# A change to a kernel

A Trainium2 kernel in raw Bass. Each change is traced through the code before it is run; then its result is given, and at the end why.

## The inputs

From the reference program:

~~~python
D_MODEL = 1024
BATCH = 1
SEQ = 512
DEPTH = 2
D_FF = 2816
N_MOD = 9
SSD_INNER = 1024
SSD_HEADDIM = 64
SSD_HEADS = SSD_INNER // SSD_HEADDIM
SSD_GROUPS = 2
SSD_STATE = 128
SSD_CONV = 5
SSD_CHUNK = 128
CONV_CH = SSD_INNER + 2 * SSD_GROUPS * SSD_STATE
MLA_HEADS = 8
QK_NOPE = 128
QK_ROPE = 64
V_DIM = 128
Q_LORA = 512
KV_LORA = 256
ATTN_WIDTH = MLA_HEADS * V_DIM
Q_BLOCK = 128
ROPE_THETA = 10000.0
IN_SPLITS = (SSD_INNER, CONV_CH, 2 * SSD_HEADS, Q_LORA, KV_LORA + QK_ROPE)
IN_COLS = sum(IN_SPLITS)
MIX_WIDTH = SSD_INNER + ATTN_WIDTH
EPS = 1e-6
kernel_name = 'hybrid_ssd_mla_macaron_encoder'
~~~

The reference program's inputs, by name, type and shape:

~~~text
x: float32 [1, 512, 1024]
c: float32 [1, 1024]
positions: int32 [1, 512]
ada_w: float32 [2, 1024, 9216]
ada_b: float32 [2, 9216]
norm_g: float32 [2, 3, 1024]
ffn_w_gate: float32 [2, 2, 1024, 2816]
ffn_w_up: float32 [2, 2, 1024, 2816]
ffn_w_down: float32 [2, 2, 2816, 1024]
w_in: float32 [2, 1024, 3424]
conv_w: float32 [2, 5, 1536]
conv_b: float32 [2, 1536]
dt_bias: float32 [2, 2, 16]
a_log: float32 [2, 2, 16]
d_skip: float32 [2, 16]
ssd_norm_g: float32 [2, 1024]
q_norm_g: float32 [2, 512]
w_q_b: float32 [2, 512, 1536]
kv_norm_g: float32 [2, 256]
w_kv_b: float32 [2, 256, 2048]
attn_norm_g: float32 [2, 1024]
w_out: float32 [2, 2048, 1024]
final_norm_g: float32 [1024]
~~~

## The kernel

This version passes the check below. Parts that the changes do not touch are left out, as marked.

~~~python
from contextlib import ExitStack
import numpy as np
import concourse.bass as bass
from concourse import mybir
F32 = mybir.dt.float32
F32R = mybir.dt.float32r
I32 = mybir.dt.int32
ACT = mybir.ActivationFunctionType
ALU = mybir.AluOpType
AXX = mybir.AxisListType.X
P = 128
DEPTH = 2
SEQ = 512
DM = 1024
DFF = 2816
KC = DM // P
FC = DFF // P
TC = SEQ // P
HEADS = 16
HD = 64
GRP = 2
NST = 128
KSZ = 5
CCH = (DM + 2 * GRP * NST) // P
MH = 8
NOPE, ROPE, VD = 128, 64, 128
QL, KVL = 512, 256
QC, KVC = QL // P, KVL // P
EPS = 1e-6
SOFT = 4 * TC
ATT_SCALE = float(NOPE + ROPE) ** -0.5
THETA = 10000.0
ITEM = 8 * P
UP_ITEMS = 2 * FC
DN_PER = 3
DN_ITEMS = KC * DN_PER
MX_ITEMS = 1 + CCH + 8 + QC + KVC + 1 + KC + 2 * 5 + KC
FF_ITEMS = UP_ITEMS + DN_ITEMS
NI = 2 * FF_ITEMS + MX_ITEMS
assert NI % 2 == 0 and FF_ITEMS % 2 == 0
TR = [0, 1] + list(range(4, CCH))
I_DT, I_CONV, I_Z = 0, 1, 1 + CCH
I_QA = I_Z + 8
I_KV = I_QA + QC
I_KR = I_KV + KVC
I_OS = I_KR + 1
I_MLA = I_OS + KC
I_OA = I_MLA + 10
P_CW = 0
P_CB = P_CW + CCH * KSZ
P_NG = P_CB + CCH
P_SG = P_NG + 3 * KC
P_QG = P_SG + KC
P_KG = P_QG + QC
P_AG = P_KG + KVC
P_AB = P_AG + KC
P_DB = P_AB + 72
P_AL = P_DB + 2 * HEADS
P_DS = P_AL + 2 * HEADS
NPAR = P_DS + HEADS
DVE_STEPS = 179
ADA_Q = 24
PRO_ANGLES = 12
TWO_PI = 2 * np.pi
C1 = 6.28125
C2 = float(np.array([np.array([TWO_PI - C1], np.float32).view(np.int32)[0] & -4096], np.int32).view(np.float32)[0])
C3 = float(TWO_PI - C1 - C2)
ROUND = 1.5 * 2.0 ** 23
PI_IN = 3.1415925
class Signal:
    def __init__(self, sem, per, first=0):
        self.sem, self.per, self.first = sem, per, first
    def at(self, layer, n):
        return layer * self.per + (self.first + n)
class Chain:
    def __init__(self, eng, sig, layer):
        self.eng, self.sig, self.layer, self.n = eng, sig, layer, 0
    def __call__(self, ins):
        ins.then_inc(self.sig.sem, 1)
        self.n += 1
        self.eng.wait_ge(self.sig.sem, self.sig.at(self.layer, self.n))
def build_trunk(nc, xT, cT, pos, invf, consts, params, finalg, w_up, w_dn, w_mx, w_ada, out):
# ... lines 83 to 85 left out
    def at(name, shape, dt, off):
        return nc.alloc_sbuf_tensor_at(name, shape, dt, offset=off)
    def sb(name, shape, dt=F32):
        size = 4
        for d in shape[1:]:
            size *= d
        off = top[0]
        top[0] += -(-size // 32) * 32
        return at(name, shape, dt, off)
    x = sb("x_res", [P, KC, SEQ])
    H0 = top[0]
    hH = sb("h_hi", [P, KC, SEQ], F32R)
    hL = sb("h_lo", [P, KC, SEQ], F32R)
# ... lines 99 to 105 left out
    par = sb("par", [P, NPAR])
# ... lines 107 to 118 left out
    K = 1024
# ... lines 120 to 129 left out
    dec = at("decay", [P, 2, HEADS, P], F32, R0 + 46 * K)
    cbuf = at("conv_acc", [P, 2, SEQ], F32, R0 + 46 * K)
    xs = at("x_feat", [P, 2, SEQ], F32, R0 + 50 * K)
    xdt = at("x_dt", [P, 2, DM], F32, R0 + 62 * K)
    xw = at("x_w", [P, DM], F32, R0 + 70 * K)
    yb = at("y_buf", [P, DM], F32, R0 + 74 * K)
# ... lines 136 to 139 left out
    yt = at("y_feat", [P, 4, P], F32, R0 + 86 * K)
    small = at("ssd_small", [P, 8, P], F32, R0 + 88 * K)
    dtt, adt, sxr, sab, sp1, sp2, uu, sea = (small[:, i, :] for i in range(8))
# ... lines 143 to 146 left out
    cfm = at("c_feat", [P, GRP, SEQ], F32, A0 + 20 * K)
    csT = at("cs_rows", [HEADS, 2, SEQ], F32, R0 + 62 * K)
    dtf = at("dt_feat", [2 * HEADS, SEQ], F32, R0 + 62 * K)
    yt2 = at("y_part", [P, DM], F32, R0 + 94 * K + 512)
# ... lines 151 to 181 left out
    ps = ctx.enter_context(nc.psum_tensor("banks", [P, 8, SEQ], F32))
    cs_dram = nc.dram_tensor("cs_rows_dram", (2, HEADS, SEQ), F32, kind="Internal").ap()
    def sem(name, per=0, first=0):
        return Signal(ctx.enter_context(nc.semaphore(name)), per, first)
    go = sem("go")
    passed = {e: sem(f"passed_{e}") for e in ("gp", "dve", "pe")}
# ... lines 188 to 236 left out
    st_up = sem("state_done", 6)
    cb_mm = sem("cb_mm", 1)
    cb_ok = sem("cb_masked_done", 1)
    r_land = [sem(f"rows_land{d}", 16 * TC) for d in range(2)]
    d_dif = sem("dif_done", 2 * TC)
    d_ex = sem("decay_exp", 2 * TC)
    m_ok = sem("m_done", 2 * TC)
    skip_x = sem("skip_x_done", TC)
    x_dt = sem("x_dt_done", 2 * TC)
    yd_mm = sem("ydiag_mm", TC)
    y_raw = sem("y_gated", TC)
    y_sq = sem("y_sq", 2 * TC)
    y_ms = sem("y_ms", TC)
    y_rs = sem("y_rs", TC)
    y_nm = sem("y_normed", 2 * TC)
    y_tr = sem("y_transposed", 2 * TC)
    y_f = sem("y_feat_done", 2 * TC)
    y_hi = sem("y_hi_done", 2 * TC)
    y_lo = sem("y_lo_done", 2 * TC)
# ... lines 256 to 296 left out
    def rows(ap):
        return ap.rearrange("a p n -> p (a n)")
    def per_head(tile, d, c):
        col = (d * TC + c) * HEADS
        return tile[:, col:col + HEADS].unsqueeze(2).to_broadcast([P, HEADS, HD])
    def heads(t):
        return t.rearrange("p (h n) -> p h n", n=HD)
    @block.sync
    def _(sp):
        sp.dma_start(cin[:, :], cT).then_inc(c_land.sem, 16)
        sp.dma_start(cst[:, :, :], consts).then_inc(pos_land.sem, 16)
        def ada_piece(group, k, m, wait):
            sp.wait_ge(ada_done.sem, wait)
            sp.wait_ge(go.sem, 1)
            src = w_ada[bass.ds(group * ADA_Q + (k * 3 + m), 1), :, :]
            sp.dma_start(ada_in[:, m, :], rows(src)).then_inc(ada_land[m].sem, 16)
        for k in range(KC):
            for m in range(3):
                if k > 1:
                    sp.wait_ge(ada_done.sem, 3 + 3 * (k - 2) + m + 1)
                dst, land = (pro_in, pro_land) if k % 2 else (ada_in, ada_land)
                sp.dma_start(dst[:, m, :], w_ada[k * 3 + m, :, :]).then_inc(land[m].sem, 16)
            if k == 0:
                sp.dma_start(x[:, :, :], xT).then_inc(x_land.sem, 16)
            if k == 1:
                sp.dma_start(posi[:, :], pos.to_broadcast([P, SEQ])).then_inc(pos_land.sem, 16)
                sp.dma_start(invs[:, :], invf).then_inc(pos_land.sem, 16)
                sp.dma_start(fing[:, :], finalg).then_inc(pos_land.sem, 16)
        with sp.Fori(0, DEPTH) as l:
            sp.wait_ge(x_new.sem, x_new.at(l, 0))
            sp.wait_ge(go.sem, 1)
            sp.dma_start(par[:, :], rows(params[bass.ds(l, 1), :, :])).then_inc(par_land.sem, 16)
            def item(n, src):
                sp.wait_ge(w_lo.sem, w_lo.at(l, n - 1))
                sp.wait_ge(go.sem, 1)
                slot = n % 2 if isinstance(n, int) else item.slot
                sp.dma_start(raw[slot][:, :], rows(src)).then_inc(w_land[slot].sem, 16)
            def ffn(j, first):
                up = l * (2 * UP_ITEMS) + j * UP_ITEMS
                dn = l * (2 * DN_ITEMS) + j * DN_ITEMS
                def up_items(i):
                    for q in range(4):
                        item.slot = q % 2
                        item(i * 4 + (first + q), w_up[bass.ds(up + i * 4 + q, 1), :, :])
# ... lines 341 to 367 left out
    def _(gp):
        gp.sem_inc(go.sem, 1)
        gp.sem_inc(w_lo.sem, 2)
        gp.memset(acc[:, :, :], 0.0).then_inc(acc_zero.sem, 1)
        gp.wait_ge(x_land.sem, 16)
        gp.tensor_tensor(sqs[:, :], x[:, 0, :], x[:, 0, :], ALU.mult).then_inc(sq_add.sem, 2)
        for c in range(1, KC):
            gp.wait_ge(sq_add.sem, c + 1)
            gp.tensor_tensor(ms[:, :], x[:, c, :], x[:, c, :], ALU.mult).then_inc(x_sq.sem, 1)
            gp.wait_ge(x_sq.sem, c)
            gp.tensor_tensor(sqs[:, :], sqs[:, :], ms[:, :], ALU.add).then_inc(sq_add.sem, 1)
        with gp.Fori(0, DEPTH) as l:
            def lo(n, slot):
                gp.wait_ge(w_hi.sem, w_hi.at(l, n + 1))
                gp.tensor_tensor(wL[slot][:, :], raw[slot][:, :], wH[slot][:, :],
                                 ALU.subtract).then_inc(w_lo.sem, 1)
            def zero(n_mod, n_x):
                gp.wait_ge(mod_sum.sem, mod_sum.at(l, n_mod))
                if n_x is not None:
                    gp.wait_ge(x_new.sem, x_new.at(l, n_x))
                gp.sem_inc(passed["gp"].sem, 1)
                gp.memset(acc[:, :, :], 0.0).then_inc(acc_zero.sem, 1)
            def ffn(j, first):
                lo(first, 0)
# ... lines 392 to 408 left out
            with gp.Fori(1, (I_QA + 5) // 2) as i:
                for q in range(2):
                    lo(i * 2 + (f + q), q)
            def wait(sig, n):
                gp.wait_ge(sig.sem, sig.at(l, n))
            def skip(c):
                gain = par[:, P_DS:P_DS + HEADS].unsqueeze(2).to_broadcast([P, HEADS, HD])
                gp.tensor_tensor(heads(xw[:, :]), heads(xtok[:, c, :]), gain,
                                 ALU.mult).then_inc(skip_x.sem, 1)
            wait(st_mm, 6)
            skip(0)
            lo(f + I_QA + 5, (I_QA + 5) % 2)
            lo(f + I_QA + 6, (I_QA + 6) % 2)
            for c in range(1, TC):
                wait(yd_mm, c)
                skip(c)
                for d in range(2):
                    gp.tensor_tensor(heads(xdt[:, d, :]), heads(xtok[:, c, :]),
                                     per_head(dtt, d, c), ALU.mult).then_inc(x_dt.sem, 1)
                if c == 1:
                    lo(f + I_OS, I_OS % 2)
                    lo(f + I_OS + 1, (I_OS + 1) % 2)
            with gp.Fori(I_OS // 2 + 1, I_MLA // 2 + 3) as i:
                for q in range(2):
                    lo(i * 2 + (f + q), q)
            def square_heads(hg):
                for h in range(4 * hg, 4 * hg + 4):
                    wait(o_ev, h + 1)
                    first = asum if h == 0 else asq
                    gp.tensor_tensor(first[:, :], ofm[:, h, :], ofm[:, h, :],
                                     ALU.mult).then_inc(a_sq.sem, 1)
                    wait(a_sq, h + 1)
                    if h:
                        gp.tensor_tensor(asum[:, :], asum[:, :], asq[:, :],
                                         ALU.add).then_inc(a_add.sem, 1)
                        wait(a_add, h)
            lo(f + I_MLA + 6, 0)
# ... lines 446 to 449 left out
            gp.sem_inc(passed["gp"].sem, 1)
# ... lines 451 to 455 left out
    def _(act):
# ... lines 457 to 462 left out
        with act.Fori(0, DEPTH) as l:
            def wait(sig, n):
                act.wait_ge(sig.sem, sig.at(l, n))
            def hi(n, slot, nth):
                wait(w_land[slot], nth * 16)
                wait(w_used, n - 1)
                act.activation(wH[slot][:, :], raw[slot][:, :], ACT.Copy).then_inc(w_hi.sem, 1)
            def root(dst, src, inverse, n, done):
                wait(inverse, n)
                act.activation(dst, src, ACT.Sqrt).then_inc(done.sem, 1)
            def norm(n):
                root(rstd[:, :], ms[:, :], ms_done, n + 1, rstd_done)
                for c in range(KC):
                    wait(u_done, n * KC + c + 1)
                    act.activation(hH[:, c, :], sq[:, c, :], ACT.Identity,
                                   bias=mod[:, n, 0, c:c + 1]).then_inc(h_hi.sem, 1)
# ... lines 479 to 498 left out
            def ahead(n):
                while issued[0] <= n:
                    m = FF_ITEMS + issued[0]
                    hi(m, m % 2, m // 2 + 1)
                    issued[0] += 1
            def used(n):
                ahead(n + 1)
                wait(w_used, FF_ITEMS + n + 1)
# ... lines 507 to 510 left out
            for s in range(CCH + 2):
# ... lines 512 to 519 left out
                if s == 3:
                    wait(d_abs, 1)
                    act.activation(sab, sab, ACT.Exp, scale=-1.0).then_inc(d_exp.sem, 1)
                    act.activation(sea[:, 0:2 * HEADS], par[:, P_AL:P_AL + 2 * HEADS],
                                   ACT.Exp).then_inc(d_exp.sem, 1)
                if 1 <= s <= CCH:
                    c = s - 1
                    wait(conv, c + 1)
                    dst = bfm[:, c, :] if c < 2 else cfm[:, c - 2, :] if c < 4 else xs[:, c % 2, :]
                    act.activation(dst, cbuf[:, c % 2, :], ACT.Silu).then_inc(csilu.sem, 1)
                if s - 2 in TR:
                    c = s - 2
                    wait(trx, TR.index(c) + 1)
                    dst = (btok[:, :, c * P:(c + 1) * P] if c < 2
                           else xtok[:, :, (c - 4) * P:(c - 3) * P])
                    act.activation(dst, ps[:, 2 + c % 2, :].rearrange("p (t n) -> p t n", t=TC),
                                   ACT.Copy).then_inc(tev.sem, 1)
            ahead(I_Z + 1)
            wait(cs_cp, 1)
            for d in range(2):
                act.dma_start(cs_dram[d, :, :], csT[:, d, :]).then_inc(cs_out.sem, 16)
            act.activation(cs3[:, :, :], cs3[:, :, :], ACT.Exp).then_inc(cs_exp.sem, 1)
            wait(cs_out, 32)
            def load_rows(c):
                for d in range(2):
                    src = cs_dram[d:d + 1, :, c * P:(c + 1) * P].to_broadcast([P, HEADS, P])
                    act.dma_start(dec[:, d, :, :], src).then_inc(r_land[d].sem, 16)
            def decay_exp(c):
                for d in range(2):
                    wait(d_dif, 2 * c + d + 1)
                    act.activation(dec[:, d, :, :], dec[:, d, :, :], ACT.Exp).then_inc(d_ex.sem, 1)
            load_rows(0)
            for z in range(2):
                used(I_Z + 4 * z + 1)
                used(I_Z + 4 * z + 3)
                for t in range(TC):
                    act.activation(zs[:, t, z * SEQ:(z + 1) * SEQ], ps[:, 4 + t, :],
                                   ACT.Silu).then_inc(z_ev.sem, 1)
            decay_exp(0)
            for q in range(7):
                if q == 5:
                    ahead(I_QA + q + 1)
                    wait(yd_mm, 1)
                    load_rows(1)
                used(I_QA + q)
                act.activation(rawq[:, q, :], ps[:, 2 + q % 2, :], ACT.Copy).then_inc(q_ev.sem, 1)
            ahead(I_OS + 1)
            for c in range(TC):
                if 1 <= c < TC - 1:
                    wait(yd_mm, c + 1)
                    load_rows(c + 1)
                if c == TC - 2:
                    for q in range(6):
                        act.activation(lsq[:, q, :], rawq[:, q, :], ACT.Square
                                       ).then_inc(l_sq.sem, 1)
                wait(y_raw, c + 1)
                for g in range(GRP):
                    act.activation(yt2[:, g * SEQ:(g + 1) * SEQ], yb[:, g * SEQ:(g + 1) * SEQ],
                                   ACT.Square, accum_out=ssq[:, g:g + 1]).then_inc(y_sq.sem, 1)
                if c + 1 < TC:
                    decay_exp(c + 1)
                root(ssq[:, 4:6], ssq[:, 2:4], y_ms, c + 1, y_rs)
                if c == TC - 1:
                    root(rstd[:, :], ms[:, :], l_ms, 1, l_rs)
                    root(rstd2, ms2, l_ms, 2, l_rs)
                for b in range(2):
                    wait(y_f, 2 * c + b + 1)
                    act.activation(hH[:, 4 * b:4 * b + 4, c * P:(c + 1) * P], yt[:, :, :],
                                   ACT.Copy).then_inc(y_hi.sem, 1)
            def rope(r, src, dst, item):
                if r:
                    wait(rp_lo, r)
                act.activation(rt[0][:, :], src, ACT.Copy).then_inc(rp_in.sem, 1)
                ahead(item)
                wait(rp_out, r + 1)
                act.activation(dst, rt[0][:, :], ACT.Copy).then_inc(rp_hi.sem, 1)
            for c in range(6):
                if c % 2 == 0:
                    ahead(I_OS + 2 + c // 2)
                wait(l_u, c + 1)
                dst = qaH[:, c, :] if c < QC else ckH[:, c - QC, :]
                act.activation(dst, rawq[:, c, :], ACT.Copy).then_inc(l_hi.sem, 1)
            ahead(I_OS + 5)
            wait(l_lo, 6)
# ... lines 604 to 642 left out
            for c in range(MH):
                wait(a_u, c + 1)
                act.activation(hH[:, c, :], ofm[:, c, :], ACT.Copy).then_inc(a_hi.sem, 1)
            ahead(MX_ITEMS - 1)
            ffn(1, FF_ITEMS + MX_ITEMS)
# ... lines 648 to 650 left out
    def _(dve):
# ... lines 652 to 654 left out
        steps = [0]
        def pro(ins):
            ins.then_inc(p_step.sem, 1)
            steps[0] += 1
            dve.wait_ge(p_step.sem, steps[0])
        dve.wait_ge(csil_done.sem, 1)
        dve.wait_ge(acc_zero.sem, 1)
        def ada_piece(m, scalar, landed, own, piece=ada_in):
            for sig, n in (landed, own):
                dve.wait_ge(sig.sem, n)
            dve.scalar_tensor_tensor(acc[:, m, :], piece[:, m, :], scalar, acc[:, m, :],
                                     ALU.mult, ALU.add).then_inc(ada_done.sem, 1)
        for k in range(KC):
            for m in range(3):
# ... lines 669 to 688 left out
        with dve.Fori(0, DEPTH) as l:
            do = Chain(dve, v_step, l)
            def wait(sig, n):
                dve.wait_ge(sig.sem, sig.at(l, n))
            def modulation(g):
                wait(mod_sum, g + 1)
                flat = mod[:, g, :, :].rearrange("p a c -> p (a c)")
                do(dve.tensor_tensor(flat, ps[:, 7, 0:ADA_Q],
                                     par[:, P_AB + g * ADA_Q:P_AB + (g + 1) * ADA_Q], ALU.add))
                do(dve.scalar_tensor_tensor(mod[:, g, 1, :], mod[:, g, 1, :], 1.0,
                                            par[:, P_NG + g * KC:P_NG + (g + 1) * KC],
                                            ALU.add, ALU.mult))
                if g != 1:
                    do(dve.tensor_scalar(mod[:, g, 2, :], mod[:, g, 2, :], 0.5, None, ALU.mult))
            def mean(dst, bank, n, done):
                do(dve.tensor_scalar(dst, ps[:, bank, :], 1.0 / n, EPS, ALU.mult, ALU.add))
                dve.reciprocal(dst, dst).then_inc(done.sem, 1)
# ... lines 706 to 709 left out
                def lo(c):
                    wait(h_hi, n * KC + c + 1)
                    dve.scalar_tensor_tensor(hL[:, c, :], sq[:, c, :], mod[:, n, 0, c:c + 1],
                                             hH[:, c, :], ALU.add, ALU.subtract
                                             ).then_inc(h_lo.sem, 1)
# ... lines 715 to 720 left out
            def residual(d, gate, bank):
                dst = x[:, bass.ds(d, 1), :].rearrange("p a n -> p (a n)")
                dve.scalar_tensor_tensor(dst, ps[:, bank, :], gate, dst,
                                         ALU.mult, ALU.add).then_inc(x_new.sem, 1)
            def square(d, n, new):
                src = x[:, bass.ds(d, 1), :].rearrange("p a n -> p (a n)")
                wait(x_new, new)
                wait(sq_add, d + n * KC)
                dve.tensor_tensor(ms[:, :], src, src, ALU.mult).then_inc(sq_mul.sem, 1)
                wait(sq_mul, d + (n * KC + 1))
                dve.tensor_tensor(sqs[:, :], sqs[:, :], ms[:, :], ALU.add).then_inc(sq_add.sem, 1)
# ... lines 732 to 784 left out
            def halves(t):
                return t.rearrange("p (d t h) -> p d t h", d=2, t=TC)
            dtv, adv, xrv = halves(dtt), halves(adt), halves(sxr)
            def softplus_start():
                wait(dt_tr, 1)
                for d in range(2):
                    src = ps[:, 5, 0:P].rearrange("p (t d h) -> p d t h", d=2, t=TC)[:, d, :, :]
                    bias = par[:, P_DB + d * HEADS:P_DB + (d + 1) * HEADS]
                    do(dve.tensor_tensor(xrv[:, d, :, :], src,
                                         bias.unsqueeze(1).to_broadcast([P, TC, HEADS]), ALU.add))
                dve.scalar_tensor_tensor(sab, sxr, -1.0, sxr, ALU.mult, ALU.max).then_inc(d_abs.sem, 1)
            def softplus_end():
                wait(d_exp, 2)
# ... lines 798 to 814 left out
            for s in range(CCH):
                wait(cen, s + 1)
                for k in (0, 1, 3, 4):
# ... lines 818 to 823 left out
                    if k < 4:
                        do(ins)
                ins.then_inc(conv.sem, 1)
                if s == 2:
                    softplus_start()
# ... lines 829 to 836 left out
            for d in range(2):
                for g in range(GRP):
# ... lines 839 to 842 left out
                    if d + g < 2:
                        do(ins)
            ins.then_inc(cb_ok.sem, 1)
            wait(cs_exp, 1)
            to_end, vdec, cdec = (cs3[:, i, :] for i in range(3))
            do(dve.tensor_tensor(uu, dtt, to_end, ALU.mult))
            def weighted(d, c, n):
                if n:
                    wait(st_mm, n)
                dve.tensor_tensor(heads(xw[:, :]), heads(xtok[:, c, :]), per_head(uu, d, c),
                                  ALU.mult).then_inc(u_w.sem, 1)
            def bank2(b):
                return ps[:, b:b + 2, :].rearrange("p b n -> p (b n)")
            def add_state(dst, src, d, c, n):
                wait(st_mm, n + 1)
                if src is None:
                    dve.tensor_copy(dst, bank2(0)).then_inc(st_up.sem, 1)
                    return
                do(dve.tensor_tensor(heads(dst), heads(src), per_head(cdec, d, c), ALU.mult))
                dve.tensor_tensor(dst, dst, bank2(0), ALU.add).then_inc(st_up.sem, 1)
            for n, c in enumerate((3, 2, 1)):
                weighted(1, c, n)
                add_state(sbk[:, c - 1, :], sbk[:, c, :] if n else None, 1, c, n)
            def differences(c):
                for d in range(2):
                    wait(r_land[d], 16 * (c + 1))
                    col = (d * TC + c) * HEADS
                    at_s = sxr[:, col:col + HEADS].unsqueeze(2).to_broadcast([P, HEADS, P])
                    do(dve.tensor_tensor(dec[:, d, :, :], dec[:, d, :, :], at_s, ALU.subtract))
                    dve.tensor_scalar(dec[:, d, :, :], dec[:, d, :, :], 0.0, None,
                                      ALU.min).then_inc(d_dif.sem, 1)
            def masked(c, d):
                wait(d_ex, 2 * c + d + 1)
                view = dec[:, d, :, :].rearrange("p (g h) n -> p g h n", g=GRP)
                cb = cbm[:, d, c, :, :].unsqueeze(2).to_broadcast([P, GRP, HEADS // GRP, P])
                dve.tensor_tensor(view, view, cb, ALU.mult).then_inc(m_ok.sem, 1)
            differences(0)
            for d in range(2):
                dve.tensor_tensor(heads(xdt[:, d, :]), heads(xtok[:, 0, :]), per_head(dtt, d, 0),
                                  ALU.mult).then_inc(x_dt.sem, 1)
            weighted(0, 0, 3)
            for d in range(2):
                masked(0, d)
            for c in range(TC - 1):
                if c:
                    weighted(0, c, 3 + c)
                add_state(sf[c][:, :], sf[c - 1][:, :] if c else None, 0, c, 3 + c)
            for c in range(TC):
                wait(yd_mm, c + 1)
                part = bank2(0)
                for d in range(2):
                    if c == (TC - 1 if d else 0):
                        continue
                    do(dve.tensor_tensor(heads(yt2[:, :]), heads(bank2(2 + 2 * d)),
                                         per_head(vdec, d, c), ALU.mult))
                    do(dve.tensor_tensor(yb[:, :], yt2[:, :], part, ALU.add))
                    part = yb[:, :]
                dve.tensor_tensor(yb[:, :], yb[:, :], zs[:, c, :], ALU.mult).then_inc(y_raw.sem, 1)
                if c + 1 < TC:
                    differences(c + 1)
                wait(y_sq, 2 * c + 2)
                do(dve.tensor_scalar(ssq[:, 2:4], ssq[:, 0:2], 1.0 / SEQ, EPS, ALU.mult, ALU.add))
                dve.reciprocal(ssq[:, 2:4], ssq[:, 2:4]).then_inc(y_ms.sem, 1)
                if c + 1 < TC:
                    masked(c + 1, 0)
                else:
                    wait(l_sum, 1)
                    mean(ms[:, :], 4, QL, l_ms)
                    wait(l_sum, 2)
                    mean(ms2, 5, KVL, l_ms)
                wait(y_rs, c + 1)
                for g in range(GRP):
                    half = yb[:, g * SEQ:(g + 1) * SEQ]
                    dve.tensor_scalar(half, half, ssq[:, 4 + g:5 + g], None,
                                      ALU.mult).then_inc(y_nm.sem, 1)
                if c + 1 < TC:
                    masked(c + 1, 1)
                for b in range(2):
                    wait(y_tr, 2 * c + b + 1)
                    if 2 * c + b:
                        wait(y_lo, 2 * c + b)
                    gain = par[:, P_SG + 4 * b:P_SG + 4 * b + 4].unsqueeze(2).to_broadcast([P, 4, P])
                    dve.tensor_tensor(yt[:, :, :],
                                      ps[:, 6 + b, :].rearrange("p (k n) -> p k n", k=4), gain,
                                      ALU.mult).then_inc(y_f.sem, 1)
                    wait(y_hi, 2 * c + b + 1)
                    put = (slice(None), slice(4 * b, 4 * b + 4), slice(c * P, (c + 1) * P))
                    dve.tensor_tensor(hL[put], yt[:, :, :], hH[put],
                                      ALU.subtract).then_inc(y_lo.sem, 1)
            def mix_residual(first, d, bank):
                wait(w_used, f + first + d + 1)
                dve.scalar_tensor_tensor(x[:, d, :], ps[:, bank + d % 2, :], mod[:, 1, 2, d:d + 1],
                                         x[:, d, :], ALU.mult, ALU.add).then_inc(x_new.sem, 1)
            def scaled(src, gain, row, n, sig_u, sig_hi, sig_lo, dsts, count):
                def lo(c):
                    wait(sig_hi, c + 1)
                    h, lo_ = dsts(c)
                    dve.tensor_tensor(lo_, src[:, c, :], h, ALU.subtract).then_inc(sig_lo.sem, 1)
                for c in range(n, n + count):
                    dve.scalar_tensor_tensor(src[:, c, :], src[:, c, :], gain(c), row,
                                             ALU.mult, ALU.mult).then_inc(sig_u.sem, 1)
                    if c > n:
                        lo(c - 1)
                lo(n + count - 1)
            def rope(r, dstH, dstL):
                wait(rp_mm, r + 1)
                if r:
                    wait(rp_lo, r)
                do(dve.tensor_tensor(rt[1][:, :], ps[:, 2, :], sinT[:, :], ALU.mult))
                do(dve.tensor_tensor(rt[0][:, :], rt[0][:, :], cosT[:, :], ALU.mult))
                dve.tensor_tensor(rt[0][:, :], rt[0][:, :], rt[1][:, :],
                                  ALU.add).then_inc(rp_out.sem, 1)
                wait(rp_hi, r + 1)
                dve.tensor_tensor(dstL, rt[0][:, :], dstH, ALU.subtract).then_inc(rp_lo.sem, 1)
            for d in range(KC):
                mix_residual(I_OS, d, 6)
# ... lines 959 to 968 left out
            for hg in range(2):
                for h in range(4):
                    wait(k_hi, 4 * hg + h + 1)
                    dve.tensor_tensor(kL[:, h, :], ps[:, h, :], kH[:, h, :],
                                      ALU.subtract).then_inc(k_lo.sem, 1)
                for t in range(TC):
                    wait(v_hi, 4 * hg + t + 1)
                    dve.tensor_tensor(vL[:, t, :], ps[:, 4 + t, :], vH[:, t, :],
                                      ALU.subtract).then_inc(v_lo.sem, 1)
                for p in range(2):
                    rope(1 + 2 * hg + p, qrH[:, p, :], qrL[:, p, :])
                for h in range(4):
                    wait(qn_hi, 4 * hg + h + 1)
                    dve.tensor_tensor(qnL[:, h, :], ps[:, 3 + h, :], qnH[:, h, :],
                                      ALU.subtract).then_inc(qn_lo.sem, 1)
                for s in range(SOFT + 2):
                    n = SOFT * hg + s
# ... lines 986 to 1000 left out
                    if s >= 2:
# ... lines 1002 to 1005 left out
                        dve.tensor_tensor(ptL[put],
                                          ps[:, 6 + m % 2, :].rearrange("p (k n) -> p k n", k=TC),
                                          ptH[put], ALU.subtract).then_inc(p_lo.sem, 1)
            wait(a_sum, 1)
            mean(ms[:, :], 6, DM, a_ms)
# ... lines 1011 to 1020 left out
        dve.tensor_scalar(ms[:, :], ps[:, 6, :], 1.0 / DM, EPS,
                          ALU.mult, ALU.add).then_inc(p_step.sem, 1)
        dve.wait_ge(p_step.sem, PRO_ANGLES + 1)
        dve.reciprocal(ms[:, :], ms[:, :]).then_inc(f_ms.sem, 1)
# ... lines 1025 to 1029 left out
    def _(pe):
        pe.sem_inc(w_used.sem, 2)
        pe.wait_ge(pos_land.sem, 64)
        def three(dst, aH, aL, bH, bL, first, last):
            pe.matmul(dst, aH, bH, start=first, stop=False)
            pe.matmul(dst, aH, bL, start=False, stop=False)
            return pe.matmul(dst, aL, bH, start=False, stop=last)
        with pe.Fori(0, DEPTH) as l:
            def wait(sig, n):
                pe.wait_ge(sig.sem, sig.at(l, n))
            def mod_vectors(g):
                wait(ada_done, ADA_Q * g)
                for q in range(3 * KC):
                    m, c = divmod(q, KC)
                    last = pe.matmul(ps[:, 7, q:q + 1], acc[:, m, c * P:(c + 1) * P],
                                     ones[:, 0:1], start=True, stop=True)
                last.then_inc(mod_sum.sem, 1)
            def sum_squares(n):
                wait(sq_add, n * KC)
                pe.matmul(ps[:, 6, :], ones, sqs[:, :], start=True, stop=True
                          ).then_inc(n_sum.sem, 1)
            def blocks(dst, slot, n, rhsH, rhsL, k0=0, last=KC, width=P, off=0,
                       arrive=None):
                for b in range(n):
                    if arrive is not None:
                        wait(arrive[0], arrive[1] + b + 1)
                    w = slice(b * width + off, b * width + off + P)
                    k = k0 + b
                    end = three(dst, wH[slot][:, w], wL[slot][:, w], rhsH[:, k, :], rhsL[:, k, :],
                                k == 0, k == last - 1)
                return end
            def ffn(j, first):
# ... lines 1062 to 1065 left out
                with pe.Fori(0, FC // 2) as i:
                    for s in range(2):
                        for q in range(2):
# ... lines 1069 to 1071 left out
                            blocks(ps[:, 2 * q + s, :], q, KC, hH, hL,
                                   arrive=None if s or q else (h_lo, 2 * j * KC)).then_inc(w_used.sem, 1)
                if j == 0:
                    mod_vectors(1)
                pe.sem_inc(passed["pe"].sem, 1)
                with pe.Fori(0, KC // 2) as i:
                    for q in range(6):
# ... lines 1079 to 1082 left out
                        n = min(8, FC - 8 * part)
                        wait(ff_lo, FC * j + 8 * part + n)
                        blocks(ps[:, 4 + s, :], q % 2, n, ffH, ffL, 8 * part,
                               FC).then_inc(w_used.sem, 1)
            ffn(0, 0)
            f = FF_ITEMS
            def ready(n):
                wait(w_lo, f + n + 1)
                return n % 2
# ... lines 1092 to 1100 left out
            for s in range(CCH + 2):
                if s < CCH:
                    if s >= 2:
                        wait(conv, s - 1)
                    slot = ready(I_CONV + s)
                    blocks(ps[:, s % 2, :], slot, KC, hH, hL).then_inc(w_used.sem, 1)
                if s == 0:
                    wait(dt_cp, 1)
# ... lines 1109 to 1137 left out
            last.then_inc(cs_mm.sem, 1)
            wait(tev, len(TR))
            for g in range(GRP):
                for t in range(TC):
# ... lines 1142 to 1145 left out
            def state(c, n):
                wait(u_w, n + 1)
                for g in range(GRP):
                    last = pe.matmul(ps[:, g, :], btok[:, c, g * NST:(g + 1) * NST],
                                     xw[:, g * SEQ:(g + 1) * SEQ], start=True, stop=True)
                last.then_inc(st_mm.sem, 1)
# ... lines 1152 to 1164 left out
                    last.then_inc(w_used.sem, 1)
                    n = 4 * z + q - 2
                    if n in (0, 2, 4):
                        if n:
                            wait(st_up, n // 2)
                        state(3 - n // 2, n // 2)
            def off_diagonal(c):
                tok = slice(c * P, (c + 1) * P)
                if c:
                    wait(y_raw, c)
                for d in range(2):
                    if c == (TC - 1 if d else 0):
                        continue
                    src = sbk[:, c, :] if d else sf[c - 1][:, :]
                    for g in range(GRP):
                        pe.matmul(ps[:, 2 + 2 * d + g, :], cfm[:, g, tok],
                                  src[:, g * SEQ:(g + 1) * SEQ], start=True, stop=True)
                wait(skip_x, c + 1)
                for g in range(GRP):
                    pe.matmul(ps[:, g, :], ident, xw[:, g * SEQ:(g + 1) * SEQ],
                              start=True, stop=False)
            def diagonal(c):
                wait(x_dt, 2 * c + 2)
                wait(m_ok, 2 * c + 2)
                for h in range(HEADS):
                    g, col = divmod(h * HD, SEQ)
                    for d in range(2):
                        last = pe.matmul(ps[:, g, col:col + HD], dec[:, d, h, :],
                                         xdt[:, d, h * HD:(h + 1) * HD],
                                         start=False, stop=(h % 8 == 7 and d == 1))
                last.then_inc(yd_mm.sem, 1)
            def transposed(c):
                wait(y_nm, 2 * c + 2)
                if c:
                    wait(y_lo, 2 * c)
                for b in range(2):
                    for k in range(4):
                        col = (4 * b + k) * P
                        last = pe.transpose(ps[:, 6 + b, k * P:(k + 1) * P], yb[:, col:col + P],
                                            ident)
                    last.then_inc(y_tr.sem, 1)
            wait(cb_ok, 1)
            for q in range(7):
                if q >= 2:
                    wait(q_ev, q - 1)
                slot = ready(I_QA + q)
                blocks(ps[:, 2 + q % 2, :], slot, KC, hH, hL).then_inc(w_used.sem, 1)
                if q < 3:
                    wait(st_up, 3 + q)
                    state(q, 3 + q)
                if q == 4:
                    wait(st_up, 6)
                    wait(z_ev, 2 * TC)
                    off_diagonal(0)
                    diagonal(0)
            wait(q_ev, 7)
            for c in range(TC):
                if c + 1 < TC:
                    off_diagonal(c + 1)
                    transposed(c)
                    diagonal(c + 1)
                else:
                    for q in range(6):
                        wait(l_sq, q + 1)
                        bank, k, n = (4, q, QC) if q < QC else (5, q - QC, KVC)
                        last = pe.matmul(ps[:, bank, :], ones, lsq[:, q, :],
                                         start=(k == 0), stop=(k == n - 1))
                        if k == n - 1:
                            last.then_inc(l_sum.sem, 1)
                    transposed(c)
            def rotate(r):
                wait(rp_in, r + 1)
                pe.matmul(ps[:, 2, :], perm, rt[0][:, :], start=True, stop=True
                          ).then_inc(rp_mm.sem, 1)
            def out_half(first, new, bank, arrive=None):
                for d in range(KC):
                    wait(x_new, new + d - 1)
                    slot = ready(first + d)
                    blocks(ps[:, bank + d % 2, :], slot, KC, hH, hL,
                           arrive=None if d else arrive).then_inc(w_used.sem, 1)
                    if first == I_OS and d == 4:
                        rotate(0)
            wait(y_lo, 2 * TC)
            out_half(I_OS, KC, 6)
            wait(l_lo, 6)
            wait(rp_lo, 1)
            for hg in range(2):
# ... lines 1252 to 1289 left out
                for s in range(SOFT + 3):
                    n = SOFT * hg + s
                    if s < SOFT:
# ... lines 1293 to 1300 left out
                        three(bank, qrH[r, h // 2, tok], qrL[r, h // 2, tok], krH[r, :],
                              krL[r, :], False, True).then_inc(s_mm.sem, 1)
                    if s >= 3 and (s - 3) % TC == TC - 1:
                        h = (n - 3) // TC
# ... lines 1305 to 1321 left out
            wait(a_add, MH - 1)
            pe.matmul(ps[:, 6, :], ones, asum[:, :], start=True, stop=True).then_inc(a_sum.sem, 1)
            out_half(I_OA, 2 * KC, 4, (a_lo, 0))
            ffn(1, FF_ITEMS + MX_ITEMS)
        pe.wait_ge(sq_add.sem, sq_add.at(DEPTH, 0))
        pe.matmul(ps[:, 6, :], ones, sqs[:, :], start=True, stop=True).then_inc(f_sum.sem, 1)
def chunks(v, n):
    return np.swapaxes(v.reshape(v.shape[:-1] + (n, P)), -1, -2)
def blocks_of(w, cols):
    w = w[:, cols]
    return np.transpose(w.reshape(-1, P, w.shape[1]), (1, 0, 2)).reshape(P, -1)
def padded(a):
    out = np.zeros((P, ITEM), a.dtype)
    out[:, :a.shape[1]] = a
    return out
def up_items(g, u):
    out = []
    for f in range(FC):
        for w in (g, u):
            out.append(blocks_of(w, slice(f * P, (f + 1) * P)))
    return out
def down_items(w):
    out = []
    for d in range(KC):
        b = blocks_of(w, slice(d * P, (d + 1) * P))
        out += [padded(b[:, q * ITEM:(q + 1) * ITEM]) for q in range(DN_PER)]
    return out
# ... lines 1349 to 1380 left out
def kernel(**inputs):
# ... lines 1382 to 1394 left out
    def wide(v):
        return np.broadcast_to(v.reshape(1, -1), (P, v.size))
# ... lines 1397 to 1425 left out
    args = [nc.dram_tensor(n, v.shape, mybir.dt.from_np(v.dtype), kind="ExternalInput").ap()
            for n, v in arrays.items()]
    out = nc.dram_tensor("out", (P, KC, SEQ), F32, kind="ExternalOutput").ap()
# ... lines 1429 to 1433 left out
~~~

## The check

Each version is built for the chip and then run in the instruction-level simulator with its race detector on. The run must end, and the outputs must be finite and agree with the reference within bounds. A version can fail by a data race, a semaphore race, a deadlock, NaN or inf, wrong values, a read of memory that it has not written, or a refusal by the build. The simulator fills memory that was never written with NaN and refuses most reads of bytes that still belong to an earlier tile. The race detector takes semaphore waits and drains, with what follows from them, as order. Queue order serves between TensorE's matmuls and transposes, except in the row-tile case below; on another engine it does not order a compute instruction's write after an earlier compute instruction's read, whatever the distance. It also counts as data races, when nothing orders them, two engines on one PSUM bank and 32-partition quadrant, reads included; two matmuls from different row tiles of one tiling mode into one bank and quadrant; and two Pool instructions in which different Q7 cores both read or both write the same 16 partitions, the cores being counted from each operand's start partition. A wait on an engine's compute instruction covers its earlier compute instructions. Most reads of SBUF or PSUM bytes last written under another tensor's name are refused, padding included.

## Change 1, to the kernel above

~~~diff
--- before.py
+++ after.py
@@ -58,7 +58,7 @@
 P_AL = P_DB + 2 * HEADS
 P_DS = P_AL + 2 * HEADS
 NPAR = P_DS + HEADS
-DVE_STEPS = 179
+DVE_STEPS = 171
 ADA_Q = 24
 PRO_ANGLES = 12
 TWO_PI = 2 * np.pi
@@ -243,7 +243,10 @@
     m_ok = sem("m_done", 2 * TC)
     skip_x = sem("skip_x_done", TC)
     x_dt = sem("x_dt_done", 2 * TC)
-    yd_mm = sem("ydiag_mm", TC)
+    off_mm = sem("y_off_mm", TC)
+    off_rd = sem("y_off_read", TC)
+    yd_mm = sem("ydiag_mm", 2 * TC)
+    part_rd = sem("ydiag_read", TC)
     y_raw = sem("y_gated", TC)
     y_sq = sem("y_sq", 2 * TC)
     y_ms = sem("y_ms", TC)
@@ -415,12 +418,18 @@
                 gain = par[:, P_DS:P_DS + HEADS].unsqueeze(2).to_broadcast([P, HEADS, HD])
                 gp.tensor_tensor(heads(xw[:, :]), heads(xtok[:, c, :]), gain,
                                  ALU.mult).then_inc(skip_x.sem, 1)
+            def y_lo_part(c):
+                for b in range(2):
+                    wait(y_hi, 2 * c + b + 1)
+                    put = (slice(None), slice(4 * b, 4 * b + 4), slice(c * P, (c + 1) * P))
+                    gp.tensor_tensor(hL[put], yt[:, :, :], hH[put],
+                                     ALU.subtract).then_inc(y_lo.sem, 1)
             wait(st_mm, 6)
             skip(0)
             lo(f + I_QA + 5, (I_QA + 5) % 2)
             lo(f + I_QA + 6, (I_QA + 6) % 2)
             for c in range(1, TC):
-                wait(yd_mm, c)
+                wait(yd_mm, 2 * c)
                 skip(c)
                 for d in range(2):
                     gp.tensor_tensor(heads(xdt[:, d, :]), heads(xtok[:, c, :]),
@@ -428,6 +437,9 @@
                 if c == 1:
                     lo(f + I_OS, I_OS % 2)
                     lo(f + I_OS + 1, (I_OS + 1) % 2)
+                y_lo_part(c - 1)
+            y_lo_part(TC - 1)
+            gp.sem_inc(passed["gp"].sem, 1)
             with gp.Fori(I_OS // 2 + 1, I_MLA // 2 + 3) as i:
                 for q in range(2):
                     lo(i * 2 + (f + q), q)
@@ -542,12 +554,13 @@
             wait(cs_out, 32)
             def load_rows(c):
                 for d in range(2):
+                    if c:
+                        wait(yd_mm, 2 * c - 1 + d)
                     src = cs_dram[d:d + 1, :, c * P:(c + 1) * P].to_broadcast([P, HEADS, P])
                     act.dma_start(dec[:, d, :, :], src).then_inc(r_land[d].sem, 16)
-            def decay_exp(c):
-                for d in range(2):
-                    wait(d_dif, 2 * c + d + 1)
-                    act.activation(dec[:, d, :, :], dec[:, d, :, :], ACT.Exp).then_inc(d_ex.sem, 1)
+            def decay_exp(c, d):
+                wait(d_dif, 2 * c + d + 1)
+                act.activation(dec[:, d, :, :], dec[:, d, :, :], ACT.Exp).then_inc(d_ex.sem, 1)
             load_rows(0)
             for z in range(2):
                 used(I_Z + 4 * z + 1)
@@ -555,19 +568,20 @@
                 for t in range(TC):
                     act.activation(zs[:, t, z * SEQ:(z + 1) * SEQ], ps[:, 4 + t, :],
                                    ACT.Silu).then_inc(z_ev.sem, 1)
-            decay_exp(0)
+            for d in range(2):
+                decay_exp(0, d)
             for q in range(7):
                 if q == 5:
                     ahead(I_QA + q + 1)
-                    wait(yd_mm, 1)
                     load_rows(1)
                 used(I_QA + q)
                 act.activation(rawq[:, q, :], ps[:, 2 + q % 2, :], ACT.Copy).then_inc(q_ev.sem, 1)
             ahead(I_OS + 1)
             for c in range(TC):
-                if 1 <= c < TC - 1:
-                    wait(yd_mm, c + 1)
-                    load_rows(c + 1)
+                if c + 1 < TC:
+                    if c:
+                        load_rows(c + 1)
+                    decay_exp(c + 1, 0)
                 if c == TC - 2:
                     for q in range(6):
                         act.activation(lsq[:, q, :], rawq[:, q, :], ACT.Square
@@ -577,7 +591,7 @@
                     act.activation(yt2[:, g * SEQ:(g + 1) * SEQ], yb[:, g * SEQ:(g + 1) * SEQ],
                                    ACT.Square, accum_out=ssq[:, g:g + 1]).then_inc(y_sq.sem, 1)
                 if c + 1 < TC:
-                    decay_exp(c + 1)
+                    decay_exp(c + 1, 1)
                 root(ssq[:, 4:6], ssq[:, 2:4], y_ms, c + 1, y_rs)
                 if c == TC - 1:
                     root(rstd[:, :], ms[:, :], l_ms, 1, l_rs)
@@ -863,20 +877,20 @@
             for n, c in enumerate((3, 2, 1)):
                 weighted(1, c, n)
                 add_state(sbk[:, c - 1, :], sbk[:, c, :] if n else None, 1, c, n)
-            def differences(c):
-                for d in range(2):
-                    wait(r_land[d], 16 * (c + 1))
-                    col = (d * TC + c) * HEADS
-                    at_s = sxr[:, col:col + HEADS].unsqueeze(2).to_broadcast([P, HEADS, P])
-                    do(dve.tensor_tensor(dec[:, d, :, :], dec[:, d, :, :], at_s, ALU.subtract))
-                    dve.tensor_scalar(dec[:, d, :, :], dec[:, d, :, :], 0.0, None,
-                                      ALU.min).then_inc(d_dif.sem, 1)
+            def differences(c, d):
+                wait(r_land[d], 16 * (c + 1))
+                col = (d * TC + c) * HEADS
+                at_s = sxr[:, col:col + HEADS].unsqueeze(2).to_broadcast([P, HEADS, P])
+                do(dve.tensor_tensor(dec[:, d, :, :], dec[:, d, :, :], at_s, ALU.subtract))
+                dve.tensor_scalar(dec[:, d, :, :], dec[:, d, :, :], 0.0, None,
+                                  ALU.min).then_inc(d_dif.sem, 1)
             def masked(c, d):
                 wait(d_ex, 2 * c + d + 1)
                 view = dec[:, d, :, :].rearrange("p (g h) n -> p g h n", g=GRP)
                 cb = cbm[:, d, c, :, :].unsqueeze(2).to_broadcast([P, GRP, HEADS // GRP, P])
                 dve.tensor_tensor(view, view, cb, ALU.mult).then_inc(m_ok.sem, 1)
-            differences(0)
+            for d in range(2):
+                differences(0, d)
             for d in range(2):
                 dve.tensor_tensor(heads(xdt[:, d, :]), heads(xtok[:, 0, :]), per_head(dtt, d, 0),
                                   ALU.mult).then_inc(x_dt.sem, 1)
@@ -887,25 +901,41 @@
                 if c:
                     weighted(0, c, 3 + c)
                 add_state(sf[c][:, :], sf[c - 1][:, :] if c else None, 0, c, 3 + c)
+            def off_parts(c):
+                wait(off_mm, c + 1)
+                if c:
+                    wait(y_tr, 2 * c)
+                dirs = [d for d in range(2) if c != (TC - 1 if d else 0)]
+                for d, dst in zip(dirs, (yt2, yb)):
+                    ins = dve.tensor_tensor(heads(dst[:, :]), heads(bank2(2 + 2 * d)),
+                                            per_head(vdec, d, c), ALU.mult)
+                    if len(dirs) == 2:
+                        do(ins)
+                if len(dirs) == 2:
+                    ins = dve.tensor_tensor(yt2[:, :], yt2[:, :], yb[:, :], ALU.add)
+                ins.then_inc(off_rd.sem, 1)
+                wait(off_rd, c + 1)
+            def y_features(c, b):
+                wait(y_tr, 2 * c + b + 1)
+                if 2 * c + b:
+                    wait(y_lo, 2 * c + b)
+                gain = par[:, P_SG + 4 * b:P_SG + 4 * b + 4].unsqueeze(2).to_broadcast([P, 4, P])
+                dve.tensor_tensor(yt[:, :, :], ps[:, 6 + b, :].rearrange("p (k n) -> p k n", k=4),
+                                  gain, ALU.mult).then_inc(y_f.sem, 1)
+            differences(1, 0)
             for c in range(TC):
-                wait(yd_mm, c + 1)
-                part = bank2(0)
-                for d in range(2):
-                    if c == (TC - 1 if d else 0):
-                        continue
-                    do(dve.tensor_tensor(heads(yt2[:, :]), heads(bank2(2 + 2 * d)),
-                                         per_head(vdec, d, c), ALU.mult))
-                    do(dve.tensor_tensor(yb[:, :], yt2[:, :], part, ALU.add))
-                    part = yb[:, :]
+                off_parts(c)
+                wait(yd_mm, 2 * c + 2)
+                dve.tensor_tensor(yb[:, :], bank2(0), yt2[:, :], ALU.add).then_inc(part_rd.sem, 1)
+                wait(part_rd, c + 1)
                 dve.tensor_tensor(yb[:, :], yb[:, :], zs[:, c, :], ALU.mult).then_inc(y_raw.sem, 1)
                 if c + 1 < TC:
-                    differences(c + 1)
+                    masked(c + 1, 0)
+                    differences(c + 1, 1)
                 wait(y_sq, 2 * c + 2)
                 do(dve.tensor_scalar(ssq[:, 2:4], ssq[:, 0:2], 1.0 / SEQ, EPS, ALU.mult, ALU.add))
                 dve.reciprocal(ssq[:, 2:4], ssq[:, 2:4]).then_inc(y_ms.sem, 1)
-                if c + 1 < TC:
-                    masked(c + 1, 0)
-                else:
+                if c + 1 == TC:
                     wait(l_sum, 1)
                     mean(ms[:, :], 4, QL, l_ms)
                     wait(l_sum, 2)
@@ -917,18 +947,10 @@
                                       ALU.mult).then_inc(y_nm.sem, 1)
                 if c + 1 < TC:
                     masked(c + 1, 1)
-                for b in range(2):
-                    wait(y_tr, 2 * c + b + 1)
-                    if 2 * c + b:
-                        wait(y_lo, 2 * c + b)
-                    gain = par[:, P_SG + 4 * b:P_SG + 4 * b + 4].unsqueeze(2).to_broadcast([P, 4, P])
-                    dve.tensor_tensor(yt[:, :, :],
-                                      ps[:, 6 + b, :].rearrange("p (k n) -> p k n", k=4), gain,
-                                      ALU.mult).then_inc(y_f.sem, 1)
-                    wait(y_hi, 2 * c + b + 1)
-                    put = (slice(None), slice(4 * b, 4 * b + 4), slice(c * P, (c + 1) * P))
-                    dve.tensor_tensor(hL[put], yt[:, :, :], hH[put],
-                                      ALU.subtract).then_inc(y_lo.sem, 1)
+                y_features(c, 0)
+                if c + 2 < TC:
+                    differences(c + 2, 0)
+                y_features(c, 1)
             def mix_residual(first, d, bank):
                 wait(w_used, f + first + d + 1)
                 dve.scalar_tensor_tensor(x[:, d, :], ps[:, bank + d % 2, :], mod[:, 1, 2, d:d + 1],
@@ -1171,32 +1193,34 @@
             def off_diagonal(c):
                 tok = slice(c * P, (c + 1) * P)
                 if c:
-                    wait(y_raw, c)
+                    wait(off_rd, c)
                 for d in range(2):
                     if c == (TC - 1 if d else 0):
                         continue
                     src = sbk[:, c, :] if d else sf[c - 1][:, :]
                     for g in range(GRP):
-                        pe.matmul(ps[:, 2 + 2 * d + g, :], cfm[:, g, tok],
-                                  src[:, g * SEQ:(g + 1) * SEQ], start=True, stop=True)
+                        last = pe.matmul(ps[:, 2 + 2 * d + g, :], cfm[:, g, tok],
+                                         src[:, g * SEQ:(g + 1) * SEQ], start=True, stop=True)
+                last.then_inc(off_mm.sem, 1)
+                if c:
+                    wait(part_rd, c)
                 wait(skip_x, c + 1)
                 for g in range(GRP):
                     pe.matmul(ps[:, g, :], ident, xw[:, g * SEQ:(g + 1) * SEQ],
                               start=True, stop=False)
-            def diagonal(c):
-                wait(x_dt, 2 * c + 2)
-                wait(m_ok, 2 * c + 2)
+            def diagonal(c, d):
+                wait(x_dt, 2 * c + d + 1)
+                wait(m_ok, 2 * c + d + 1)
                 for h in range(HEADS):
                     g, col = divmod(h * HD, SEQ)
-                    for d in range(2):
-                        last = pe.matmul(ps[:, g, col:col + HD], dec[:, d, h, :],
-                                         xdt[:, d, h * HD:(h + 1) * HD],
-                                         start=False, stop=(h % 8 == 7 and d == 1))
+                    last = pe.matmul(ps[:, g, col:col + HD], dec[:, d, h, :],
+                                     xdt[:, d, h * HD:(h + 1) * HD],
+                                     start=False, stop=(h % 8 == 7 and d == 1))
                 last.then_inc(yd_mm.sem, 1)
             def transposed(c):
                 wait(y_nm, 2 * c + 2)
                 if c:
-                    wait(y_lo, 2 * c)
+                    wait(y_f, 2 * c)
                 for b in range(2):
                     for k in range(4):
                         col = (4 * b + k) * P
@@ -1216,13 +1240,15 @@
                     wait(st_up, 6)
                     wait(z_ev, 2 * TC)
                     off_diagonal(0)
-                    diagonal(0)
+                    diagonal(0, 0)
+                    diagonal(0, 1)
             wait(q_ev, 7)
             for c in range(TC):
                 if c + 1 < TC:
                     off_diagonal(c + 1)
+                    diagonal(c + 1, 0)
                     transposed(c)
-                    diagonal(c + 1)
+                    diagonal(c + 1, 1)
                 else:
                     for q in range(6):
                         wait(l_sq, q + 1)
~~~

### Trace

**Step 1, the diff in order.**
- `DVE_STEPS` goes from 179 to 171.
- New semaphores `off_mm` and `off_rd` (per TC) and `part_rd` (per TC). `yd_mm` becomes 2*TC per layer.
- Pool: `y_lo_part(c)` is new. It reads `yt` and `hH`, writes `hL` and increments `y_lo`. The wait on `yd_mm` becomes 2c, and a `passed["gp"]` increment is added before the Fori.
- ScalarE: `load_rows` waits on `yd_mm` per direction. `decay_exp` takes a direction, and `decay_exp(c + 1, 0)` moves to the head of the trip.
- VectorE: `differences(c, d)` is per direction. `off_parts` reads banks 2-5 into `yt2`/`yb`. `part_rd` marks the read of banks 0-1. `y_features` has no `hL` write, and `differences(c + 2, 0)` sits between its two calls.
- TensorE: `off_diagonal` waits on `off_rd` and `part_rd`, `diagonal(c, d)` is split by direction, and `transposed` waits on `y_f` instead of `y_lo`.

**Step 2, the step constant.** The old loop had two `do` calls per direction for 1+2+2+1 = 6 directions, so 12. In `off_parts`, c=0 and c=3 have one direction and no `do`; c=1 and c=2 have two each, so 4. `differences` is still called 8 times with one `do` each: (0,0), (0,1), (1,0), three of (c+1,1), and (2,0), (3,0). The change is -8, and 179 - 8 = 171. The constant agrees.

**Step 3, order of the counters.** `d_dif` is raised in the order (0,0)=1, (0,1)=2, (1,0)=3, (1,1)=4, (2,0)=5, (2,1)=6, (3,0)=7, (3,1)=8. `decay_exp` waits for `2 * c + d + 1`, which matches. `m_ok` and `d_ex` follow the same order. `yd_mm` is 1, 2 for c=0 and 3, 4 for c=1, so `wait(yd_mm, 2 * c)` on Pool at c=1 means both directions of chunk 0.

**Step 4, the first rows.** ScalarE at q=5 runs `load_rows(1)`: d=0 waits `yd_mm` 1, d=1 waits `yd_mm` 2. TensorE runs `diagonal(0, 0)` and `diagonal(0, 1)` after q=4, whose waits (`st_up` 6, `z_ev` 8, `skip_x` 1, `m_ok` 1 and 2, `x_dt` 1 and 2) are met by VectorE, ScalarE and Pool work placed ahead. VectorE has meanwhile stopped in `differences(1, 0)` on `r_land[0]` at 32. TensorE needs nothing later from VectorE to reach `yd_mm` 2, so this opens. Can the DMA overwrite `dec` while it is read? The last reader of `dec[:, 0]` is `diagonal(0, 0)`, closed by `yd_mm` 1.

**Step 5, VectorE and TensorE at chunk 0.** `off_parts(0)` waits `off_mm` 1 and reads banks 4 and 5 into `yt2`, raising `off_rd` to 1. VectorE then waits `yd_mm` 2, reads banks 0 and 1 and raises `part_rd` to 1. TensorE in `off_diagonal(1)` waits `off_rd` 1 before writing banks 2-5, and `part_rd` 1 before writing banks 0 and 1. ScalarE's reads of banks 2 and 3 are closed by `wait(q_ev, 7)`. No engine pair meets in one bank here. The add takes one PSUM input, `bank2(0)`, beside the SBUF `yt2`, within the Trainium skill's PSUM page rule of at most one tensor input from PSUM.

**Step 6, TensorE `diagonal(1, 0)`.** It waits `x_dt` 3 and `m_ok` 3. Pool at c=1 passes `yd_mm` 2, writes `xw` and both `xdt` halves, and `x_dt` becomes 4. `masked(1, 0)` waits `d_ex` 3, from ScalarE's `decay_exp(1, 0)`, which waits only `d_dif` 3, already raised. So `yd_mm` becomes 3. The `xw` and `xdt` overwrites are behind `yd_mm` 2.

**Step 7, the rest of chunk 0 up to the transposes.** VectorE raises `y_raw` 1, then does `masked(1, 0)` and `differences(1, 1)` (`r_land[1]` at 32, landed). ScalarE raises `y_sq` 2 and runs `decay_exp(1, 1)`. VectorE raises `y_ms`, ScalarE `y_rs`, VectorE `y_nm` 2 and then `masked(1, 1)`. TensorE `transposed(0)` raises `y_tr` to 2, and `diagonal(1, 1)` can follow, giving `yd_mm` 4. VectorE `y_features(0, 0)` waits `y_tr` 1 and raises `y_f` to 1.

**Step 8, who loads chunk 2?** After `y_features(0, 0)` VectorE runs `differences(2, 0)`, since `c + 2 < TC` holds at c=0. Its first line is `wait(r_land[d], 16 * (c + 1))`, so `r_land[0]` must reach 48. Loads so far are `load_rows(0)` and `load_rows(1)`, giving 32. The next 16 comes from `load_rows(2)`, issued on ScalarE by `if c: load_rows(c + 1)` at the head of trip c=1.

**Step 9, can ScalarE reach trip c=1?** At the tail of its trip c=0 stands `for b in range(2): wait(y_f, 2 * c + b + 1)`. For b=0 it waits 1, which is met, and `y_hi` becomes 1. For b=1 it waits `y_f` 2. The only increment of `y_f` is in `y_features`, and the second one is `y_features(0, 1)`, which VectorE issues after `differences(2, 0)`. VectorE waits for `r_land[0]` 48 from ScalarE's trip 1, while ScalarE waits for `y_f` 2 from behind that wait. The PSUM page calls both queues strict FIFO, and each wait stands in its own engine's program ahead of the needed instruction, so neither side can pass the other.

**Step 10, can another source break the cycle?** The printed calls of `load_rows` are for 0, 1, and c+1 at c=1 and 2. The row semaphore is per direction, so direction 1 cannot fill it. The layer offset is 0 in the first layer, so no leftover count helps. The cycle is independent of timing.

**Step 11, the other places.** Pool's `y_lo_part(0)` gets b=0 done (`y_hi` 1, `y_lo` 1) and then stops on `y_hi` 2. The write of `hL` follows `y_hi` 1, hence `y_tr` and TensorE's projections, which closes the old reads of `hL`. The overwrite of `yt` by `y_features(0, 1)` would be closed by `wait(y_lo, 1)`. TensorE continues to `off_diagonal(2)` and stops on `off_rd` 2. No printed line waits on `passed["gp"]`.

**Step 12, forecast.** No race was found in the stretch that executes before the stall. The certain fault is the VectorE/ScalarE cycle in chunk 0 of layer 0: `differences(2, 0)` needs rows that ScalarE issues only after `y_f` 2. The version should hang there.

Verdict before the run: it deadlocks (chance of passing: 2 in 100).

### Result

The version deadlocked.

~~~text
DeadlockException: Deadlock detected!
simulate(): machine quiescent with 24 timeline(s) still parked — deadlock:
  Core 0: ACT waits for DVE, DVE waits for ACT.
  The program has branches, so an instruction said to be still to come may never run.
  Core 0: ACT is stuck at I-1879 (Activation, kernel.py:601): y_feat_done (Sem178) is 1 and must be >= 2. DVE I-3617 (TensorTensor, kernel.py:923) adds 1 on each pass of its loop, and DVE is stuck in that loop at I-3621; 7 more instructions would add to it.
  Core 0: DVE is stuck at I-3621 (TensorTensor, kernel.py:884): rows_land0 (Sem161) is 32 and must be >= 48. ACT I-1728 (DMACopy, kernel.py:560) adds 16 on each 
~~~

## Trying a fix

Steps 8 and 9 found it: DVE I-3621 (`kernel.py:884`) has `rows_land0` at 32 of 48, ACT I-1879 has `y_feat_done` at 1 of 2. The repair must issue `y_features(c, 1)` before `differences(c + 2, 0)`; swapping them on VectorE keeps every ScalarE wait.

~~~diff
--- before.py
+++ after.py
@@ -949,7 +949,7 @@
                     masked(c + 1, 1)
                 y_features(c, 0)
+                y_features(c, 1)
                 if c + 2 < TC:
                     differences(c + 2, 0)
-                y_features(c, 1)
             def mix_residual(first, d, bank):
                 wait(w_used, f + first + d + 1)
~~~

`y_f` reaches 2 without new rows, so ScalarE enters trip 1 and `load_rows(2)` needs only `yd_mm` 3 and 4, which TensorE gives without further VectorE work. Chunk 3 follows alike. The `d_dif` order and 171 steps stay. The remaining risk is a second fault past the stall: Pool now reads `yt` late, and left-out lines place other tensors there. The printed waits on `y_lo` 8 make that unlikely. Chance of passing: 87 in 100.

The patched version passed the check.

The run confirms the cause: with the two calls swapped the check ends without a race or deadlock; the patched version was not run on a chip. The patch cures the cycle, adding no wait. It gives up the place of `differences(c + 2, 0)` between the two `y_features` calls; the split by direction stays. "The repair must issue" is too strong: ScalarE could instead issue direction 0's rows before its `y_f` waits.

## Why change 1 failed

The deciding rule comes from the code: a wait may not stand ahead, in its own engine's program, of the instruction on which the awaited increment depends. The Trainium skill's PSUM page calls the ScalarE and VectorE queues strict FIFO, so a chip would hang too (not run).

Before the change, VectorE asked in trip c for the rows of chunk c+1 only. ScalarE had issued them at q == 5 or at the head of that same trip, ahead of the trip's `y_f` waits.

The trace in hindsight. The forecast was right, and by the real cause. Steps 8 and 9 decided it, and they hold: the rows needed by `differences(2, 0)` were set against the place where ScalarE issues them. The message's "7 more instructions would add to it" agrees with eight `y_f` increments per layer, one of them done. Recounted, step 2 gives 12 old calls against 4 new ones, hence 179 - 8 = 171, and the patched version keeps that count. The passing run settles that the remaining new handshakes finish under the check. Step 11 noted that no printed line waits on `passed["gp"]`; no conclusion rested on it.

To carry over. When a prefetch consumer is moved earlier on one engine, find the instruction that issues its DMA on the other engine, and check that no wait ahead of that issue needs something placed behind the consumer.
